# A change to a kernel

A Trainium2 kernel in Tile. Each change is traced through the code before it is run; then its result is given, and at the end why.

## The inputs

From the reference program:

~~~python
D_MODEL = 1024
BATCH = 1
SEQ = 512
DEPTH = 2
N_A_LAYERS = DEPTH // 2
N_B_LAYERS = DEPTH - N_A_LAYERS
EXPAND = 2
D_A = EXPAND * D_MODEL
POOL_WINDOWS = (2, 4, 8, 16)
N_POOL_GROUPS = len(POOL_WINDOWS)
POOL_GW = D_A // N_POOL_GROUPS
ATTN_PAIRS = ((128, 1), (512, 4), (2048, 16))
N_GROUPS = len(ATTN_PAIRS)
N_HEADS = 16
HEAD_DIM = D_MODEL // N_HEADS
D_B = N_HEADS * HEAD_DIM
BLK = 128
DN_ALPHA = (2 * DEPTH) ** 0.25
DN_BETA = (8 * DEPTH) ** -0.25
LN_EPS = 1e-5
NEG_INF = -1e30
DEPTH_2 = 1
MIX_W = 1024
CONV_K = 3
CONV_GROUPS = 8
HEAD_DIM_2 = 64
N_KV = 4
HPG = N_HEADS // N_KV
KV_W = N_KV * HEAD_DIM_2
L_CMP = 32
STRIDE_CMP = 16
CMP_HIDDEN = 128
L_SEL = 64
N_SEL_BLOCKS = 16
WINDOW = 512
Q_BLOCK = 16
CHUNK = 128
GM_GROUPS = 8
GM_GW = MIX_W // GM_GROUPS
N_BRANCH = 3
EPS = 1e-6
NEG = -1e30
A_OFF = 0
A_COLS = 4 * MIX_W
B_OFF = A_OFF + A_COLS
B_COLS = 2 * MIX_W + 6 * KV_W + 3 * N_HEADS
C_OFF = B_OFF + B_COLS
C_COLS = 3 * MIX_W
G_OFF = C_OFF + C_COLS
def setup_inputs(seed=0):
    out = dict(first_inputs(seed))
    for name, value in second_inputs(seed + 1).items():
        if name != "x":
            out[name + "_2"] = value
    for name, value in third_inputs(seed + 2).items():
        if name != "x":
            out[name + "_3"] = value
    return out
def setup_inputs(seed=0):
    import zlib
    import numpy as np
    out = dict(_drawn_inputs(seed))
    spreads = {}
    factors = {'norm2_w_3': 3.184}
    for name, (base, spread) in spreads.items():
        noise = np.random.default_rng([zlib.crc32(name.encode()), seed]).standard_normal(out[name].shape)
        drawn = base * np.exp(spread * noise) if base else spread * noise
        out[name] = __import__('jax').numpy.asarray(drawn.astype(out[name].dtype))
    for name, factor in factors.items():
        out[name] = (out[name] * factor).astype(out[name].dtype)
    return out
~~~

## The kernel

This version passes the check below. Parts that the changes do not touch are left out, as marked.

~~~python
import math
from contextlib import ExitStack
import numpy as np
import concourse.bass as bass
import concourse.tile as tile
from concourse import mybir
F32 = mybir.dt.float32
F32R = mybir.dt.float32r
I32 = mybir.dt.int32
U8 = mybir.dt.uint8
AF = mybir.ActivationFunctionType
ALU = mybir.AluOpType
AX = mybir.AxisListType
PSUM = bass.MemoryType.PSUM
P = 128
S = 512
D = 1024
NT = S // P
KT = D // P
ALPHA = 4.0 ** 0.25
LN_EPS = 1e-5
EPS = 1e-6
NEG = -1e30
POOL_W = (2, 4, 8, 16)
SLOPES_1 = [[2.0 ** (-8.0 * (g * 16 + h + 1) / 48) for h in range(16)] for g in range(3)]
# ... lines 26 to 34 left out
class K:
    def __init__(self, ctx, tc, I):
        self.tc, self.nc, self.I = tc, tc.nc, I
        self.tasks, self.cols = [], {}
        ep = ctx.enter_context
        self.const = ep(tc.tile_pool(name="const", bufs=1))
        self.wp = ep(tc.tile_pool(name="wp", bufs=3))
        self.big = ep(tc.tile_pool(name="big", bufs=6))
        self.wk = ep(tc.tile_pool(name="wk", bufs=2))
        self.sm = ep(tc.tile_pool(name="sm", bufs=3))
        self.mmp = ep(tc.tile_pool(name="mmp", bufs=3, space=PSUM))
        self.sp = ep(tc.tile_pool(name="sp", bufs=2, space=PSUM))
        self.tp = ep(tc.tile_pool(name="tp", bufs=2, space=PSUM))
        self.op = ep(tc.tile_pool(name="op", bufs=1, space=PSUM))
        self.dr = ep(tc.tile_pool(name="dr", bufs=1, space=bass.MemoryType.DRAM))
    def b16(self, dt=F32, shape=(P, KT, S), name="b"):
        return self.big.tile(list(shape), dt, name=name, tag="b16")
    def f(self, name, shape=(P, S), dt=F32):
        return self.wk.tile(list(shape), dt, name=name, tag="f", bufs=8)
    def qt(self, name, shape=(P, S), dt=F32):
        return self.wk.tile(list(shape), dt, name=name, tag="q", bufs=2)
    def a(self, name, shape=(P, S), dt=F32):
        return self.wk.tile(list(shape), dt, name=name, tag="a", bufs=6)
    def x4(self, name, shape=(P, D), dt=F32):
        return self.wk.tile(list(shape), dt, name=name, tag="x4", bufs=6)
    def small(self, shape, tag="sm", dt=F32, bufs=None):
        return self.sm.tile(list(shape), dt, name=tag, tag=tag, bufs=bufs)
    def mm(self, shape=(P, S), name="mm"):
        return self.mmp.tile(list(shape), F32, name=name, tag="mm")
    def ps_s(self, shape=(P, S)):
        return self.sp.tile(list(shape), F32, name="S", tag="S")
    def ps_t(self, shape=(P, NT, P)):
        return self.tp.tile(list(shape), F32, name="T", tag="T")
    def ps_o(self, shape=(P, S)):
        return self.op.tile(list(shape), F32, name="O", tag="O")
    def col(self, name, shape):
        t = self.const.tile(list(shape), F32, name=name)
# ... lines 72 to 78 stand in the diff
        t = self.x4("row", (P, n))
        self.nc.sync.dma_start(out=t, in_=bass.AP(tensor=ap.tensor, offset=ap.offset, ap=[[0, P], [1, n]]))
        return t
    def wraw(self, src, kt, n):
        r = self.wp.tile([P, kt, n], F32, name="wr", tag="wr", bufs=3)
        self.nc.sync.dma_start(out=r, in_=src)
        return r
    def w(self, src, kt, n=P):
        with self.tc.high_priority():
            r = self.wraw(src, kt, n)
            h = self.wp.tile([P, kt, n], F32R, name="wh", tag="wh")
            l = self.wp.tile([P, kt, n], F32R, name="wl", tag="wl")
            self.nc.scalar.activation(h, r, AF.Copy)
            self.nc.vector.tensor_sub(l, r, h.bitcast(F32))
        return h, l
    def split(self, hi, lo, src):
        self.nc.scalar.activation(hi, src, AF.Copy)
        self.nc.vector.tensor_sub(lo, src, hi.bitcast(F32))
    def prod_a(self, ps, w, x, kt, first=True, last=True, tok=slice(0, S), k0=0):
        mm = self.nc.tensor.matmul
        (wh, wl), (xh, xl) = w, x
        for k in range(kt):
            mm(ps, lhsT=wh[:, k], rhs=xh[:, k0 + k, tok], start=first and k == 0, stop=False)
            mm(ps, lhsT=wh[:, k], rhs=xl[:, k0 + k, tok], start=False, stop=False)
            mm(ps, lhsT=wl[:, k], rhs=xh[:, k0 + k, tok], start=False, stop=last and k == kt - 1)
    def form_a(self, src, x, kt=KT, tok=slice(0, S), n=P):
        w = self.w(src, kt, n)
        ps = self.mm((n, tok.stop - tok.start))
        self.prod_a(ps, w, x, kt, tok=tok)
        return ps
    def prod_b(self, ps, ws, x, sel, kts, k0=0, first=True, last=True):
# ... lines 110 to 127 left out
    def form_b(self, src, x, evac, sels, kts=(4, 4), k0w=0, k0x=0, pair=True):
        ws = self.w_b(src, k0w, kts)
        n = len(sels)
        i = 0
        while i < n:
            c = 2 if pair and i + 1 < n else 1
            ps = self.mm((P, c, 256))
            for j in range(c):
                self.prod_b(ps[:, j], ws, x, sels[i + j], kts, k0=k0x)
            evac(i, c, ps)
            i += c
    def rsqrt(self, v, n, mult, eps):
        nc = self.nc
        x = self.small((P, n), "rs_x")
        nc.vector.tensor_scalar(x, v, mult, eps, op0=ALU.mult, op1=ALU.add)
        y = self.small((P, n), "rs_y")
        s = self.small((P, n), "rs_s", I32)
        nc.vector.tensor_scalar(s, x.bitcast(I32), 1, None, op0=ALU.logical_shift_right)
        nc.vector.tensor_scalar(y.bitcast(I32), s, -1.0, float(0x5F3759DF), op0=ALU.mult, op1=ALU.add)
        a = self.small((P, n), "rs_a")
        for _ in range(3):
            nc.vector.tensor_mul(a, y, y)
            nc.vector.tensor_mul(a, a, x)
            nc.vector.tensor_scalar(a, a, -0.5, 1.5, op0=ALU.mult, op1=ALU.add)
            nc.vector.tensor_mul(y, y, a)
        return y
    def mean_rstd(self, halves, eps):
# ... lines 155 to 158 left out
        mv = self.small((P, 2), "mv")
        nc.vector.bn_aggr(mv, st)
        return mv[:, 0:1], self.rsqrt(mv[:, 1:2], 1, 1.0, eps)
    def bcast_tok(self, src, n=NT):
# ... lines 163 to 166 left out
    def ln_stats(self, st, j, y):
        t = self.ps_t()
        for n in range(NT):
            self.nc.tensor.transpose(t[:, n], y[:, n * P:(n + 1) * P], self.ident)
        for n in range(NT):
            self.nc.vector.bn_stats(st[:, n, j], t[:, n])
    def ln_end(self, st, eps):
        mv = self.small((P, NT, 2), "mv4", bufs=1)
        for n in range(NT):
            self.nc.vector.bn_aggr(mv[:, n], st[:, n])
        m = self.bcast_tok(mv[:, :, 0])
        return m, self.bcast_tok(self.rsqrt(mv[:, :, 1], NT, 1.0, eps))
    def rms_add(self, ps, j, x, kt=KT):
# ... lines 180 to 182 left out
        self.nc.tensor.matmul(ps, lhsT=self.ones, rhs=sq, start=j == 0, stop=j == kt - 1)
    def rms_end(self, ps, n=NT):
# ... lines 185 to 190 left out
    def modulate(self, j, x, r, A, B, dst):
        t = self.f("md")
        self.nc.vector.tensor_mul(t, x, r)
        self.nc.scalar.activation(t, t, AF.Identity, scale=A[:, j:j + 1], bias=B[:, j:j + 1])
        self.split(dst[0][:, j], dst[1][:, j], t)
# ... lines 196 to 226 left out
    def bg(self, n):
        for _ in range(n):
            if self.tasks:
                self.tasks.pop(0)()
# ... lines 231 to 235 left out
        self.ident = self.col("ident", (P, P))
# ... lines 237 to 242 left out
def block1(k, xT):
    nc, I = k.nc, k.I
    acc = k.b16(name="xT")
# ... lines 246 to 255 left out
    for half in range(2):
        z = None
        for g in (2 * half, 2 * half + 1):
# ... lines 259 to 280 left out
            for m in range(4):
                ps = k.form_a(I["w_in_a"][16 + 4 * g + m], x)
                sg = k.f("sg")
                nc.scalar.activation(sg, ps, AF.Silu)
                ps = k.form_a(I["w_grp_a"][g, m], (pg[:, 0], pg[:, 1]), kt=4)
                t = k.f("zt")
                nc.vector.scalar_tensor_tensor(t, ps, scale_a[:, 4 * g + m:4 * g + m + 1], sg, op0=ALU.mult, op1=ALU.mult)
                kk = 4 * (g % 2) + m
                k.split(z[0][:, kk], z[1][:, kk], t)
                k.bg(1)
        for j in range(8):
            ps = k.form_a(I["w_out_a"][j, :, 8 * half:8 * half + 8], z)
            a = acc[:, j]
            if half == 0:
                nc.vector.scalar_tensor_tensor(a, a, ALPHA, ps, op0=ALU.mult, op1=ALU.add)
            else:
                nc.vector.tensor_add(a, a, ps)
                k.ln_stats(st, j, a)
            k.bg(1)
    h1 = k.b16(F32R, name="h1h"), k.b16(F32R, name="h1l")
    mean, rstd = k.ln_end(st, LN_EPS)
    for j in range(8):
        a = acc[:, j]
        ln_apply(k, 0, j, a, mean, rstd)
        k.split(h1[0][:, j], h1[1][:, j], a)
    return acc, h1
def ln_apply(k, l, j, a, mean, rstd):
    nc = k.nc
    nc.vector.tensor_sub(a, a, mean)
    nc.vector.tensor_mul(a, a, rstd)
    nc.scalar.activation(a, a, AF.Identity, scale=k.vec("ln_g", l)[:, j:j + 1], bias=k.vec("ln_b", l)[:, j:j + 1])
def block1b(k, acc, h1, x2d, A, B):
    nc, I = k.nc, k.I
    accd = k.dr.tile([P, KT, S], F32, name="accd")
    for q in range(2):
        nc.scalar.dma_start(out=accd[:, 4 * q:4 * q + 4], in_=acc[:, 4 * q:4 * q + 4])
    ctx = ctx_steps(k)
# ... lines 318 to 325 stand in the diff
    M, L = (mgt[:, 11], mgt[:, 12]), (mgt[:, 13], mgt[:, 14])
    nat = [lambda t, kk, n=n: t[:, kk, n * P:(n + 1) * P] for n in range(NT)]
    perm = [lambda t, kk, n=n: t[:, kk, n:S:NT] for n in range(NT)]
    V = [None] * 3
    for j in range(8):
        if j % 2 == 0:
            for g in range(3):
                V[g] = k.x4(f"v{g}", (P, NT, 256))
                k.form_b(I["w_v"][4 * g + j // 2], h1,
                         lambda i, c, ps, g=g: nc.scalar.activation(V[g][:, i:i + c], ps, AF.Copy),
                         nat if g == 0 else perm)
        q, kk = [None] * 3, [None] * 3
        for g in range(3):
            for nm, dst, src in (("q", q, I["w_in_b"]), ("k", kk, I["w_k"])):
                ps = k.form_a(src[8 * g + j], h1)
                t = k.f("qk")
                o, i_ = (t, ps) if g == 0 else (t.rearrange("p (r i) -> p r i", r=NT), ps.rearrange("p (i r) -> p r i", r=NT))
                if nm == "q":
                    nc.scalar.activation(o, i_, AF.Copy, scale=0.125)
# ... lines 345 to 361 stand in the diff
                    pe = k.a("pe", (P, 2, 256))
                    blocks = []
                    for a in range(2):
                        n = 2 * n2 + a
                        qa = (q[0] if g == 0 else q[1])[r, n * P:(n + 1) * P]
                        c0 = 0
# ... lines 368 to 380 stand in the diff
                    tps = k.ps_t()
                    for a, b in blocks:
                        nc.tensor.transpose(tps[:, 2 * a + b], pe[:, a, b * P:(b + 1) * P], k.ident)
                    pt = k.a("pt", (P, NT, P))
                    b0 = 2 * blocks[0][0] + blocks[0][1]
                    if n2:
                        nc.scalar.activation(pt[:, b0:], tps[:, b0:], AF.Copy)
                    else:
# ... lines 389 to 403 stand in the diff
    sgt = k.b16(name="sgt")
    for j in range(8):
        ps = k.form_a(I["w_in_b"][24 + j], h1)
        nc.scalar.activation(sgt[:, j], ps, AF.Silu)
    acc = k.b16(name="acc1")
    for q in range(2):
        nc.sync.dma_start(out=acc[:, 4 * q:4 * q + 4], in_=accd[:, 4 * q:4 * q + 4])
    stp = mgt[:, 0:2].rearrange("p a b c -> p (a b c)").rearrange("p (a b) -> p a b", a=NT)
    nc.vector.tensor_copy(stp[:, :, :16], M[1])
    nc.vector.tensor_copy(stp[:, :, 16:], L[1])
    def permute(src, n, to_nat, tag):
        tps = k.ps_t((n, NT, P))
        for r in range(NT):
            nc.tensor.transpose(tps[:, r], src[:, r], k.ident)
        row = k.f("prow", (n, S))
        if to_nat:
            nc.vector.tensor_copy(row.rearrange("p (i r) -> p r i", r=NT), tps)
        else:
            nc.vector.tensor_copy(row.rearrange("p (r i) -> p r i", r=NT), tps.rearrange("p a b -> p (a b)").rearrange("p (i r) -> p r i", r=NT))
        tp2 = k.ps_t((P, NT, n))
        for r in range(NT):
            nc.tensor.transpose(tp2[:, r], row[:, r * P:(r + 1) * P], k.ident[:n, :n])
# ... lines 426 to 450 left out
    mg = k.b16(F32R, name="mgh"), k.b16(F32R, name="mgl")
    for j in range(8):
        t0, t1 = k.ps_t(), k.ps_t()
        for n in range(NT):
            nc.tensor.transpose(t0[:, n], O0[:, n, 2 * j:2 * j + 2].rearrange("p a b -> p (a b)"), k.ident)
        c = k.f("mc")
        nc.scalar.activation(c, t0.rearrange("p a b -> p (a b)"), AF.Copy)
        for n in range(NT):
            nc.tensor.transpose(t1[:, n], O1[:, n, 2 * j:2 * j + 2].rearrange("p a b -> p (a b)"), k.ident)
# ... lines 460 to 462 left out
        k.split(mg[0][:, j], mg[1][:, j], c)
    st = k.small((P, NT, 8, 6), "bst", bufs=1)
    for j in range(8):
        ps = k.form_a(I["w_out_b"][j], mg)
        a = acc[:, j]
        nc.vector.scalar_tensor_tensor(a, a, ALPHA, ps, op0=ALU.mult, op1=ALU.add)
        k.ln_stats(st, j, a)
    mean, rstd = k.ln_end(st, LN_EPS)
    ss = k.mm((1, S))
    for j in range(8):
        ln_apply(k, 1, j, acc[:, j], mean, rstd)
        nc.sync.dma_start(out=x2d[:, j], in_=acc[:, j])
        k.rms_add(ss, j, acc[:, j])
    r = k.rms_end(ss)
    h = k.b16(F32R, name="h2h"), k.b16(F32R, name="h2l")
    for j in range(8):
        k.modulate(j, acc[:, j], r, A, B, h)
    return h
def branch(k, i, y, hT, mT, js=range(8)):
    nc, I = k.nc, k.I
    for j in js:
        th = k.f("th")
        nc.scalar.activation(th, k.form_a(I["w_g2"][8 * i + j], hT), AF.Tanh, scale=0.5)
        ps = k.form_a(I["w_br"][i, j], y)
        if i == 0:
            nc.vector.scalar_tensor_tensor(mT[:, j], th, 1.0, ps, op0=ALU.add, op1=ALU.mult)
        else:
            nc.vector.scalar_tensor_tensor(th, th, 1.0, ps, op0=ALU.add, op1=ALU.mult)
            nc.gpsimd.tensor_add(mT[:, j], mT[:, j], th)
def branch_a(k, hT):
    nc, I = k.nc, k.I
    cw, cb = k.col("conv_w", (P, 8, 3)), k.col("conv_b", (P, 8))
    y = k.b16(F32R, name="yAh"), k.b16(F32R, name="yAl")
    m = []
    yield y, m
    for j in range(8):
        cg = k.f("cg")
        nc.scalar.activation(cg, k.form_a(I["w_a2"][8 + j], hT), AF.Copy)
        u = k.f("cu", (P, S + 2))
        nc.gpsimd.memset(u[:, :2], 0.0)
        nc.vector.tensor_mul(u[:, 2:], cg, k.form_a(I["w_a2"][16 + j], hT))
        c = k.f("cc")
        nc.vector.tensor_scalar(c, u[:, :S], cw[:, j, 0:1], cb[:, j:j + 1], op0=ALU.mult, op1=ALU.add)
        nc.vector.scalar_tensor_tensor(c, u[:, 1:S + 1], cw[:, j, 1:2], c, op0=ALU.mult, op1=ALU.add)
        nc.vector.scalar_tensor_tensor(c, u[:, 2:], cw[:, j, 2:3], c, op0=ALU.mult, op1=ALU.add)
# ... lines 508 to 513 left out
    m.append(k.b16(name="mT"))
# ... lines 515 to 517 left out
def block2(k, hT, x2d, x3d):
    nc, I = k.nc, k.I
    nat = [lambda t, kk, n=n: t[:, kk, n * P:(n + 1) * P] for n in range(NT)]
# ... lines 521 to 524 left out
    kcmp = k.const.tile([P, 2, 2, 32], F32, name="kcmp")
    nc.gpsimd.memset(kcmp, 0.0)
    vbd = k.const.tile([64, 2, 2, 64], F32, name="vbd")
    nc.gpsimd.memset(vbd, 0.0)
    for nm in ("k", "v"):
        kg = k.b16(shape=(P, 16, 125), name="kg")
        nc.sync.dma_start(out=kg[:, :, 124], in_=I["pos_c" + nm])
        for tl in range(2):
            ps = k.form_a(I["w_c" + nm][tl], hT)
            for hf in range(2):
                hh = 2 * tl + hf
                v = ps[64 * hf:64 * hf + 64].rearrange("p (j m b) -> p b m j", m=8, b=2)
                for b in range(2):
                    for mh in range(2):
                        o = kg[64 * b:64 * b + 64, 8 * mh:8 * mh + 8, 31 * hh:31 * hh + 31]
                        i_ = v[:, b, :, mh:mh + 31]
                        if mh:
                            nc.vector.tensor_copy(o, i_)
                        else:
                            nc.scalar.activation(o, i_, AF.Copy)
        ph = k.mm((P, 125))
        for q in range(4):
            w1 = k.wraw(I[f"w_c{nm}1"][:, 4 * q:4 * q + 4], 4, P)
            for m in range(4):
                mm_i = 4 * q + m
# ... lines 550 to 560 stand in the diff
            pk = pk.rearrange("p (a b j) -> p a b j", a=2, b=2)
            for par in range(2):
# ... lines 563 to 569 stand in the diff
                nc.tensor.matmul(pv, lhsT=hs[:, 2 * kp:2 * kp + 2].rearrange("p a b -> p (a b)"), rhs=w2, start=True, stop=True)
                for i in range(2):
                    nc.vector.tensor_copy(vbd[32 * i:32 * i + 32, kp, i], pv[32 * i:32 * i + 32])
    KK, VV = [], []
    for b in range(2):
        t = k.x4("ks", (P, 2, S))
        for tl in range(2):
            nc.scalar.activation(t[:, tl], k.form_a(I["w_ks"][2 * b + tl], hT), AF.Copy)
        KK.append(t)
    for b in range(2):
        t = k.x4("vs", (P, NT, 256))
        k.form_b(I["w_vs"][b], hT, lambda i, c, ps, t=t: nc.vector.tensor_copy(t[:, i:i + c], ps), nat)
        VV.append(t)
    ps = k.form_a(I["w_gl"], hT, n=48)
    gt = k.f("gt", (48, S))
    nc.scalar.activation(gt, ps, AF.Copy)
# ... lines 586 to 592 stand in the diff
    ON = k.b16(shape=(P, NT, 16, 64), name="ON")
    fill = branch_a(k, hT)
    yA, mA = next(fill)
    for kp in range(2):
        for i in range(4):
            q = k.qt("q")
            nc.scalar.activation(q, k.form_a(I["w_q2"][4 * kp + i], hT), AF.Copy, scale=0.125)
            hs = slice(8 * kp + i, 8 * kp + i + 5, 4)
            sps = k.ps_s((P, NT, 2, 32))
            for n in range(NT):
                nc.tensor.matmul(sps[:, n].rearrange("p a b -> p (a b)"), lhsT=q[:, n * P:(n + 1) * P],
                                 rhs=kcmp[:, kp].rearrange("p a b -> p (a b)"), start=True, stop=True)
            sb = k.a("sb", (P, NT, 2, 32))
            for par in range(2):
                nc.vector.scalar_tensor_tensor(sb[:, :, par], RC, SLOPES_2[8 * kp + 4 * par + i], sps[:, :, par], op0=ALU.mult, op1=ALU.add)
            m = k.small((P, NT, 2), "cm")
            nc.vector.tensor_reduce(m, sb, axis=AX.X, op=ALU.max)
            nc.vector.tensor_sub(sb, sb, m[:, :, :, None].to_broadcast([P, NT, 2, 32]))
            pe = k.a("pe", (P, NT, 2, 32))
            nc.scalar.activation(pe, sb, AF.Exp)
            l = k.small((P, NT, 2), "cl")
            nc.vector.tensor_reduce(l, pe, axis=AX.X, op=ALU.add)
            nc.vector.reciprocal(l, l)
            nc.vector.tensor_mul(l, l, gN[:, :, hs, 0])
            nc.vector.tensor_scalar(l[:, 0], l[:, 0], vc0, None, op0=ALU.mult)
            tps = k.ps_t((64, NT, P))
            for n in range(NT):
                nc.tensor.transpose(tps[:, n], pe[:, n].rearrange("p a b -> p (a b)"), k.ident)
            pt = k.a("pt", (64, NT, P))
            nc.scalar.activation(pt, tps, AF.Copy)
            po = k.ps_o((P, NT, 2, 64))
# ... lines 624 to 626 left out
            for par in range(2):
# ... lines 628 to 630 left out
                B = k.f("B")
                nc.gpsimd.tensor_scalar(B, RS, SLOPES_2[h], 0.0, op0=ALU.mult, op1=ALU.add)
                po = k.ps_o((P, NT, 2, 64))
                lt = k.small((P, NT, 2), "lt")
                for n in range(NT):
                    W = (n + 1) * P
                    for b in range(2):
                        sps = k.ps_s((P, W))
                        nc.tensor.matmul(sps, lhsT=q[rr, n * P:(n + 1) * P], rhs=KK[b][rr, kp, :W], start=True, stop=True)
                        sb = k.a("sb", (P, W))
# ... lines 641 to 645 left out
                        tps = k.ps_t((P, n + 1, P))
                        for c in range(n + 1):
                            nc.tensor.transpose(tps[:, c], pe[:, c * P:(c + 1) * P], k.ident)
                        pt = k.a("pt", (P, n + 1, P))
# ... lines 650 to 667 left out
    for j in range(8):
        z = k.f("cz")
        nc.scalar.activation(z, k.form_a(I["w_z2"][j], hT), AF.Silu)
        tps = k.ps_t()
# ... lines 672 to 683 left out
    def evac(i, c, ps, cc):
        nc.scalar.activation(vN[:, i:i + c, cc * 256:(cc + 1) * 256], ps, AF.Gelu_apprx_tanh)
        if cc == 3:
            for n in range(i, i + c):
                a = vN[:, n]
                mean, rstd = k.mean_rstd([a[:, :512], a[:, 512:]], EPS)
# ... lines 690 to 692 left out
    for cc in range(4):
        k.form_b(I["w_v2"][cc], hT, lambda i, c, ps, cc=cc: evac(i, c, ps, cc), nat)
    y = k.b16(F32R, name="yCh"), k.b16(F32R, name="yCl")
    for j in range(8):
# ... lines 697 to 700 left out
        sps = k.ps_s((P, NT, P))
# ... lines 702 to 709 left out
    mo = k.b16(F32R, name="moh"), k.b16(F32R, name="mol")
    for j in range(8):
        nc.scalar.activation(mo[0][:, j], mT[:, j], AF.Copy, scale=0.5)
        nc.vector.scalar_tensor_tensor(mo[1][:, j], mT[:, j], 0.5, mo[0][:, j].bitcast(F32), op0=ALU.mult, op1=ALU.subtract)
    res = k.b16(name="x2r")
    for q in range(4):
        nc.sync.dma_start(out=res[:, 2 * q:2 * q + 2], in_=x2d[:, 2 * q:2 * q + 2])
    acc = k.b16(name="acc2")
    ss = k.ps_o((1, S))
    for j in range(8):
        ps = k.form_a(I["w_out2"][j], mo)
        nc.scalar.activation(acc[:, j], ps, AF.Copy)
        k.rms_add(ss, j, acc[:, j])
    r = k.rms_end(ss)
    ss = k.ps_o((1, S))
    g = k.cols["G2"]
    for j in range(8):
        a = acc[:, j]
        nc.vector.tensor_mul(a, a, r)
        nc.vector.scalar_tensor_tensor(a, a, g[:, j:j + 1], res[:, j], op0=ALU.mult, op1=ALU.add)
        nc.sync.dma_start(out=x3d[:, j], in_=a)
        k.rms_add(ss, j, a)
    r = k.rms_end(ss)
    h = k.b16(F32R, name="h3h"), k.b16(F32R, name="h3l")
# ... lines 734 to 749 stand in the diff
    k.ctxd = k.dr.tile([P, 8, 2, P], F32, name="ctxd")
    A, B = k.cols["Ac"], k.cols["Bc"]
    hc = k.b16(F32R, shape=(P, 2, KT, CT), name="hc")
    x = (hc[:, 0], hc[:, 1])
    ss = k.mm((1, CT))
    for q in range(4):
        t = k.f("ctx", (P, 2, CT))
        nc.sync.dma_start(out=t, in_=I["ctx"][:, 2 * q:2 * q + 2])
# ... lines 758 to 760 left out
    for q in range(4):
        t = k.f("ctx", (P, 2, CT))
        nc.sync.dma_start(out=t, in_=I["ctx"][:, 2 * q:2 * q + 2])
        nc.vector.tensor_mul(t, t, r[:, None, :].to_broadcast([P, 2, CT]))
        for j in range(2):
            c = 2 * q + j
            nc.scalar.activation(t[:, j], t[:, j], AF.Identity, scale=A[:, c:c + 1], bias=B[:, c:c + 1])
        k.split(x[0][:, 2 * q:2 * q + 2], x[1][:, 2 * q:2 * q + 2], t)
    yield
    vc = k.b16(shape=(P, 2, D), name="vc")
    sels = [lambda t, kk, n=n: t[:, kk, n * P:(n + 1) * P] for n in range(2)]
    for cc in range(4):
        k.form_b(I["w_i3"][cc], x, lambda i, c, ps, cc=cc: nc.scalar.activation(vc[:, i:i + c, cc * 256:(cc + 1) * 256], ps, AF.Copy), sels)
        yield
    for h in range(8):
# ... lines 776 to 791 stand in the diff
                nc.tensor.transpose(tps[:, 2 * d + c], kk[:, d, c * P:(c + 1) * P], k.ident)
        kn = nl.rearrange("p d (c i) -> p (d c) i", i=P)
        nc.vector.tensor_copy(kn, tps)
        po = k.ps_o((P, 2, P))
        for d in range(2):
            for c in range(2):
                nc.tensor.matmul(po[:, d], lhsT=kn[:, 2 * d + c], rhs=vc[:, c, h * P:(h + 1) * P], start=c == 0, stop=c == 1)
        st = kk[:, 0].rearrange("p (d i) -> p d i", i=P)
        nc.scalar.activation(st, po, AF.Copy)
        nc.sync.dma_start(out=k.ctxd[:, h], in_=st)
# ... lines 802 to 870 stand in the diff
    nc.sync.dma_start(out=SS[:, 1, NT - 1], in_=k.ctxd[:, h, 1])
    for d in range(2):
# ... lines 873 to 879 stand in the diff
        for c in cs:
            nc.tensor.matmul(ps[:, c], lhsT=kn[:, c], rhs=V[:, c, hv], start=True, stop=True)
        for c in cs:
            o = c + 1 if d == 0 else c - 1
            nc.vector.scalar_tensor_tensor(SS[:, d, o], SS[:, d, c], dec[:, d, c:c + 1], ps[:, c], op0=ALU.mult, op1=ALU.add)
    po = k.ps_o((P, NT, P))
    for c in range(NT):
        cs = slice(c * P, (c + 1) * P)
        nc.tensor.matmul(po[:, c], lhsT=A[:, c], rhs=V[:, c, hv], start=True, stop=False)
        nc.tensor.matmul(po[:, c], lhsT=QI[:, 0, cs], rhs=SS[:, 0, c], start=False, stop=False)
        nc.tensor.matmul(po[:, c], lhsT=QI[:, 1, cs], rhs=SS[:, 1, c], start=False, stop=True)
    ss = k.small((P, NT), "ss4")
    o = k.f("o3", (P, NT, P))
    for c in range(NT):
        nc.scalar.activation(o[:, c], po[:, c], AF.Square, accum_out=ss[:, c:c + 1])
    r = k.rsqrt(ss, NT, 1.0 / P, EPS)
    nc.vector.tensor_mul(o, po, r[:, :, None].to_broadcast([P, NT, P]))
    sg = k.f("sg3")
    nc.scalar.activation(sg, k.form_a(I["w_gg3"][h], hT), AF.Silu)
    tps = k.ps_t()
    for c in range(NT):
        nc.tensor.transpose(tps[:, c], o[:, c], k.ident)
    nc.vector.scalar_tensor_tensor(sg, tps.rearrange("p a b -> p (a b)"), gnw, sg, op0=ALU.mult, op1=ALU.mult)
    k.split(y[0][:, h], y[1][:, h], sg)
def block3(k, hT, x3d, out):
    nc, I = k.nc, k.I
    nat = [lambda t, kk, n=n: t[:, kk, n * P:(n + 1) * P] for n in range(NT)]
    rst = k.wk.tile([P, S], F32, name="rst", tag="cR", bufs=1)
    nc.sync.dma_start(out=rst, in_=I["rst"])
    masks = k.const.tile([P, len(LEVELS) + 2, P], U8, name="masks")
    mf = k.x4("mf", (P, len(LEVELS) + 2, P))
    nc.sync.dma_start(out=mf, in_=I["masks"])
    nc.vector.tensor_copy(masks, mf)
    gnw = k.col("gnw", (P, 1))
# ... lines 914 to 974 stand in the diff
        nc.scalar.activation(mo[0][:, j], yT[:, j], AF.Copy, scale=0.5)
        nc.vector.scalar_tensor_tensor(mo[1][:, j], yT[:, j], 0.5, mo[0][:, j].bitcast(F32), op0=ALU.mult, op1=ALU.subtract)
    res = k.b16(name="x3r")
    for q in range(4):
        nc.sync.dma_start(out=res[:, 2 * q:2 * q + 2], in_=x3d[:, 2 * q:2 * q + 2])
    ss = k.ps_o((1, S))
    g = k.cols["gt1"]
    for j in range(8):
        ps = k.form_a(I["w_out3"][j], mo)
        nc.vector.scalar_tensor_tensor(res[:, j], ps, g[:, j:j + 1], res[:, j], op0=ALU.mult, op1=ALU.add)
        k.rms_add(ss, j, res[:, j])
    r = k.rms_end(ss)
    h2 = k.b16(F32R, name="h4h"), k.b16(F32R, name="h4l")
    for j in range(8):
        k.modulate(j, res[:, j], r, k.cols["A4"], k.cols["B4"], h2)
    fw, fb = k.colb("fdw", (P, NF, 9)), k.col("fdb", (P, NF))
    g, fin = k.cols["gt2"], k.vec("final_w")
    acc = k.b16(name="acc3")
    ss = k.ps_o((1, S))
    for c0 in range(0, NF, 4):
        nk = min(4, NF - c0)
        ft = k.b16(F32R, shape=(P, 2, 4, S), name="ft")
        for jj in range(nk):
            j = c0 + jj
# ... lines 999 to 1010 left out
        for j in range(8):
# ... lines 1012 to 1017 left out
            if c0 + nk == NF:
                nc.vector.scalar_tensor_tensor(a, a, g[:, j:j + 1], res[:, j], op0=ALU.mult, op1=ALU.add)
                k.rms_add(ss, j, a)
    r = k.rms_end(ss)
    for j in range(8):
        a = acc[:, j]
        nc.vector.scalar_tensor_tensor(a, a, fin[:, j:j + 1], r, op0=ALU.mult, op1=ALU.mult)
        nc.sync.dma_start(out=out[:, j], in_=a)
def body(tc, I, out):
    nc = tc.nc
    with ExitStack() as ctx:
        k = K(ctx, tc, I)
        k.setup()
        x2d = k.dr.tile([P, KT, S], F32, name="x2d")
        x3d = k.dr.tile([P, KT, S], F32, name="x3d")
        c2, c3, cc3 = (k.sc[:, i] for i in range(3))
        for n, i, c, g in (("Bc", 0, cc3, None), ("Ac", 1, cc3, ("norm1_w",))):
            k.add_vec(n, "w_mod", "b_mod", i, c, g, g is not None)
        k.add_vec("B2", "w_ada", "b_ada", 0, c2)
        k.add_vec("A2", "w_ada", "b_ada", 1, c2, ("g_pre",), True)
        k.add_vec("G2", "w_ada", "b_ada", 2, c2, ("g_post",))
        k.add_vec("B3", "w_mod", "b_mod", 0, c3)
        k.add_vec("A3", "w_mod", "b_mod", 1, c3, ("norm1_w",), True)
        k.add_vec("gt1", "w_mod", "b_mod", 2, c3)
        k.add_vec("B4", "w_mod", "b_mod", 3, c3)
        k.add_vec("A4", "w_mod", "b_mod", 4, c3, ("norm2_w",), True)
        k.add_vec("gt2", "w_mod", "b_mod", 5, c3)
        acc, h1 = block1(k, I["xT"])
        h2 = block1b(k, acc, h1, x2d, k.cols["A2"], k.cols["B2"])
        h3 = block2(k, h2, x2d, x3d)
        block3(k, h3, x3d, out)
def pack_a(w):
    k, n = w.shape
    return w.reshape(k // P, P, n // P, P).transpose(2, 1, 0, 3)
def pack_b(w):
    k, n = w.shape
    return w.reshape(k // P, P, n // 256, 256).transpose(2, 1, 0, 3)
def pack_c(w):
    k, n = w.shape
    return w.reshape(k // P, P, n // S, S).transpose(2, 1, 0, 3)
def cols(v):
    return v.reshape(-1, P).T
def constants():
    f = np.float32
    p = np.arange(P)[:, None]
    out = {"ident": np.eye(P, dtype=f), "invcnt": np.repeat((1.0 / np.arange(1, 17, dtype=f))[None], P, 0)}
# ... lines 1064 to 1152 left out
    I = {n[3:]: nc.dram_tensor(n, v.shape, mybir.dt.from_np(v.dtype), kind="ExternalInput").ap() for n, v in arrays.items()}
# ... lines 1154 to 1158 left out
~~~

## The check

Each version is built for the chip and then run in the instruction-level simulator with its race detector on. The run must end, and the outputs must be finite and agree with the reference within bounds. A version can fail by a data race, a semaphore race, a deadlock, NaN or inf, wrong values, a read of memory that it has not written, or a refusal by the build. The simulator fills memory that was never written with NaN and refuses most reads of bytes that still belong to an earlier tile. Tile gives a tile its slot at its first write; tiles of one tag take their slots in the order in which the code first writes them, while other ready work may be reordered; a deadlock over slots is found when the kernel is built. The race detector takes semaphore waits and drains, with what follows from them, as order. Queue order serves between TensorE's matmuls and transposes, except in the row-tile case below; on another engine it does not order a compute instruction's write after an earlier compute instruction's read, whatever the distance. It also counts as data races, when nothing orders them, two engines on one PSUM bank and 32-partition quadrant, reads included; two matmuls from different row tiles of one tiling mode into one bank and quadrant; and two Pool instructions in which different Q7 cores both read or both write the same 16 partitions, the cores being counted from each operand's start partition. A wait on an engine's compute instruction covers its earlier compute instructions. Most reads of SBUF or PSUM bytes last written under another tensor's name are refused, padding included.

## Change 1, to the kernel above

~~~diff
--- before.py
+++ after.py
@@ -72,7 +72,7 @@
         self.nc.sync.dma_start(out=t, in_=self.I[name])
         return t
     def colb(self, name, shape):
-        t = self.wk.tile(list(shape), F32, name=name, tag="B", bufs=5)
+        t = self.wk.tile(list(shape), F32, name=name, tag="B", bufs=4)
         self.nc.sync.dma_start(out=t, in_=self.I[name])
         return t
     def row(self, ap, n=D):
@@ -318,8 +318,6 @@
     next(ctx)
     R = k.wk.tile([P, 4, P], F32, name="R", tag="cR", bufs=1)
     nc.sync.dma_start(out=R, in_=I["R"])
-    R0 = R[:, 0:2].rearrange("p a b -> p (a b)")
-    R12 = R[:, 2:4]
     O0 = k.b16(shape=(P, NT, 16, 64), name="O0")
     O1 = k.b16(shape=(P, NT, 16, 64), name="O1")
     mgt = k.x4("mgt", (P, 16, NT, 16))
@@ -345,17 +343,16 @@
                 else:
                     nc.vector.tensor_copy(o, i_)
                 dst[g] = t
-        for hh in range(2):
-            h = 2 * j + hh
-            r = slice(64 * hh, 64 * hh + 64)
-            B0 = k.wk.tile([P, 256], F32, name="B", tag="B", bufs=5)
-            nc.gpsimd.tensor_scalar(B0, R0, SLOPES_1[0][h], None, op0=ALU.mult)
-            B1 = k.wk.tile([P, 2, P], F32, name="B", tag="B", bufs=5)
-            for i in range(2):
-                nc.gpsimd.tensor_scalar(B1[:, i], R12[:, i], SLOPES_1[1 + i][h], None, op0=ALU.mult)
+        for g in range(2):
             po = k.ps_o((P, 2, NT, 64))
-            hv = (h % 4) * 64
-            for g in range(2):
+            for hh in range(2):
+                h = 2 * j + hh
+                r = slice(64 * hh, 64 * hh + 64)
+                hv = (h % 4) * 64
+                B = k.wk.tile([P, 2, P], F32, name="B", tag="B", bufs=4)
+                for i in range(2):
+                    nc.gpsimd.tensor_scalar(B[:, i], R[:, 2 * g + i], SLOPES_1[g + (i if g else 0)][h], 0.0, op0=ALU.mult, op1=ALU.add)
+                B = B.rearrange("p a b -> p (a b)")
                 for n2 in range(2):
                     sps = k.ps_s((P, 2, 256))
                     sb = k.a("sb", (P, 2, 256))
@@ -368,13 +365,11 @@
                         if g == 0:
                             c0 = P if n == 0 else 0
                             nc.tensor.matmul(sps[:, a, c0:], lhsT=qa, rhs=kk[0][r, (n - 1) * P + c0:(n + 1) * P], start=True, stop=True)
-                            Bt = B0
                         else:
                             nc.tensor.matmul(sps[:, a, :P], lhsT=qa, rhs=kk[1][r, n * P:(n + 1) * P], start=True, stop=True)
                             nc.tensor.matmul(sps[:, a, P:], lhsT=q[2][r, n * P:(n + 1) * P], rhs=kk[2][r, n * P:(n + 1) * P], start=True, stop=True)
-                            Bt = B1.rearrange("p a b -> p (a b)")
                         m = M[g][:, n, h:h + 1]
-                        nc.vector.tensor_tensor_reduce(out=sb[:, a, c0:], in0=sps[:, a, c0:], in1=Bt[:, c0:], scale=-1.0, scalar=3e38,
+                        nc.vector.tensor_tensor_reduce(out=sb[:, a, c0:], in0=sps[:, a, c0:], in1=B[:, c0:], scale=-1.0, scalar=3e38,
                                                        op0=ALU.add, op1=ALU.min, accum_out=m)
                         nc.scalar.activation(pe[:, a, c0:], sb[:, a, c0:], AF.Exp, bias=m, scale=-1.0, accum_out=L[g][:, n, h:h + 1])
                         blocks += [(a, b) for b in range(c0 // P, 2)]
@@ -389,15 +384,15 @@
                         nc.vector.tensor_copy(pt[:, b0:], tps[:, b0:])
                     for a, b in blocks:
                         n = 2 * n2 + a
-                        if g == 0:
-                            rhs = V[0][:, n - 1 + b, hv:hv + 64]
-                        else:
-                            rhs = V[1 + b][:, n, hv:hv + 64]
+                        rhs = (V[0][:, n - 1 + b, hv:hv + 64] if g == 0 else V[1 + b][:, n, hv:hv + 64])
                         first = b == 0 or (g == 0 and n == 0)
-                        nc.tensor.matmul(po[:, g, n], lhsT=pt[:, 2 * a + b], rhs=rhs, start=first, stop=b == 1)
-            nc.vector.tensor_copy(O0[:, :, h], po[:, 0])
-            nc.scalar.activation(O1[:, :, h], po[:, 1], AF.Copy)
-            k.bg(4)
+                        nc.tensor.matmul(po[:, hh, n], lhsT=pt[:, 2 * a + b], rhs=rhs, start=first, stop=b == 1)
+                k.bg(2)
+            o = (O0, O1)[g][:, :, 2 * j:2 * j + 2].rearrange("p n h d -> p h n d")
+            if g == 0:
+                nc.vector.tensor_copy(o, po)
+            else:
+                nc.scalar.activation(o, po, AF.Copy)
             next(ctx, None)
     for _ in ctx:
         pass
@@ -550,11 +545,11 @@
                 nc.tensor.matmul(ph, lhsT=w1[:, m], rhs=kg[:, mm_i], start=mm_i == 0, stop=mm_i == 15)
         pb = k.small((P, 1), "pb", bufs=2)
         nc.vector.tensor_copy(pb, ph[:, 124:125])
-        hs = k.wk.tile([P, 4, 32], F32, name="hs", tag="B", bufs=5)
+        hs = k.wk.tile([P, 4, 32], F32, name="hs", tag="B", bufs=4)
         nc.vector.memset(hs, 0.0)
         nc.scalar.activation(hs[:, :, :31], ph[:, :124].rearrange("p (h j) -> p h j", h=4), AF.Silu, bias=pb)
         if nm == "k":
-            w2 = k.wk.tile([P, P], F32, name="w2", tag="B", bufs=5)
+            w2 = k.wk.tile([P, P], F32, name="w2", tag="B", bufs=4)
             nc.sync.dma_start(out=w2, in_=I["w_ck2"])
             pk = k.mm((P, P))
             nc.tensor.matmul(pk, lhsT=w2, rhs=hs.rearrange("p a b -> p (a b)"), start=True, stop=True)
@@ -563,7 +558,7 @@
                 rr = slice(64 * par, 64 * par + 64)
                 nc.vector.tensor_copy(kcmp[rr, :, par], pk[rr, :, par])
         else:
-            w2 = k.wk.tile([P, 64], F32, name="w2", tag="B", bufs=5)
+            w2 = k.wk.tile([P, 64], F32, name="w2", tag="B", bufs=4)
             nc.sync.dma_start(out=w2, in_=I["w_cv2"])
             for kp in range(2):
                 pv = k.mm((64, 64))
@@ -586,7 +581,7 @@
     tps = k.ps_t((P, NT, 48))
     for n in range(NT):
         nc.tensor.transpose(tps[:, n], gt[:, n * P:(n + 1) * P], k.ident[:48, :48])
-    gN = k.wk.tile([P, NT, 16, 3], F32, name="gN", tag="B", bufs=5)
+    gN = k.wk.tile([P, NT, 16, 3], F32, name="gN", tag="B", bufs=4)
     gv = gN.rearrange("p n h b -> p n (h b)")
     nc.scalar.activation(gv, tps, AF.Tanh, scale=0.5)
     nc.vector.tensor_scalar(gv, gv, 0.5, 0.5, op0=ALU.mult, op1=ALU.add)
@@ -734,16 +729,14 @@
     for j in range(8):
         k.modulate(j, acc[:, j], r, k.cols["A3"], k.cols["B3"], h)
     return h
-def decay(k, ps2, kk, sp):
+def decay(k, ps2, t, sp, tp=None):
     nc = k.nc
     for d in range(2):
-        nc.vector.tensor_scalar(kk[:, d], ps2[d], -40.0, None, op0=ALU.max)
-    nc.scalar.activation(sp, kk, AF.Exp, scale=-1.0)
+        nc.vector.tensor_scalar(t[:, d], ps2[d], -40.0, None, op0=ALU.max)
+    nc.scalar.activation(sp, t, AF.Exp, scale=-1.0)
     nc.scalar.activation(sp, sp, AF.Ln, bias=1.0)
-    nc.gpsimd.tensor_add(kk, kk, sp)
-    nc.scalar.activation(kk, kk, AF.Exp, scale=-1.0)
+    nc.vector.tensor_add(t, t, sp)
     nc.vector.tensor_scalar(sp, sp, LOG_G_MIN, None, op0=ALU.min)
-    return kk, sp
 def ctx_steps(k):
     nc, I = k.nc, k.I
     CT = 256
@@ -776,16 +769,17 @@
         pf = k.form_a(I["w_f3"][h], x, tok=slice(0, CT))
         pb = k.form_a(I["w_f3"][8 + h], x, tok=slice(0, CT))
         w = k.x4("cx", (P, 4, CT))
-        kk, nl = decay(k, (pf, pb), w[:, :2], w[:, 2:])
+        kk, nl = w[:, :2], w[:, 2:]
+        decay(k, (pf, pb), kk, nl)
         one = k.ones.to_broadcast([P, CT])
         for d in range(2):
             nc.vector.tensor_tensor_scan(nl[:, d], one, nl[:, d], 0.0, op0=ALU.mult, op1=ALU.add)
         e = k.small((P, 1), "pe_c")
         nc.vector.tensor_scalar(e, nl[:, 0, CT - 1:CT], -1.0, None, op0=ALU.mult)
-        nc.scalar.activation(nl[:, 0], nl[:, 0], AF.Exp, bias=e)
-        nc.scalar.activation(nl[:, 1], nl[:, 1], AF.Exp, scale=-1.0)
-        nc.vector.tensor_mul(kk[:, 0], kk[:, 0], nl[:, 0])
-        nc.vector.tensor_mul(kk[:, 1, 1:], kk[:, 1, 1:], nl[:, 1, :CT - 1])
+        nc.vector.tensor_sub(kk[:, 0], nl[:, 0], kk[:, 0])
+        nc.vector.tensor_add(kk[:, 1, 1:], nl[:, 1, :CT - 1], kk[:, 1, 1:])
+        nc.scalar.activation(kk[:, 0], kk[:, 0], AF.Exp, bias=e)
+        nc.scalar.activation(kk[:, 1], kk[:, 1], AF.Exp, scale=-1.0)
         tps = k.ps_t()
         for d in range(2):
             for c in range(2):
@@ -802,69 +796,65 @@
         yield
 LEVELS = (128, 64, 32, 16, 8)
 DIAG = 4
-def gla_head(k, h, hT, V, rst, masks, gnw, DB, y):
+def gla_head(k, h, hT, V, R, rst, masks, gnw, DB, y):
     nc, I = k.nc, k.I
     pf = k.form_a(I["w_f3"][h], hT)
     pb = k.form_a(I["w_f3"][8 + h], hT)
-    kk, nl = decay(k, (pf, pb), k.x4("kk", (P, 2, S)), k.x4("sp", (P, 2, S)))
+    t, nl = k.x4("kk", (P, 2, S)), k.x4("sp", (P, 2, S))
+    decay(k, (pf, pb), t, nl)
     q = k.f("q3")
     nc.scalar.activation(q, k.form_a(I["w_q3"][h], hT), AF.Copy)
-    pp = k.x4("pp", (P, 2, S))
+    pp = R[:, 1::2]
     nc.vector.tensor_tensor_scan(pp[:, 0], rst, nl[:, 0], 0.0, op0=ALU.mult, op1=ALU.add)
     nc.vector.memset(pp[:, 1, 0:1], 0.0)
     nc.vector.tensor_tensor_scan(pp[:, 1, 1:], nl[:, 1, :S - 1], rst[:, 1:], 0.0, op0=ALU.add, op1=ALU.mult)
+    nc.vector.tensor_sub(R[:, 0], R[:, 1], t[:, 0])
+    nc.vector.tensor_add(R[:, 2], R[:, 3], t[:, 1])
     dd = k.x4("dd", (P, 2, S))
     b8 = lambda t: t.rearrange("p (b l) -> p b l", l=DIAG)
     pm = [b8(pp[:, d])[:, :, DIAG // 2:DIAG // 2 + 1].to_broadcast([P, S // DIAG, DIAG]) for d in range(2)]
     nc.vector.tensor_sub(b8(dd[:, 0]), b8(pp[:, 0]), pm[0])
-    nc.gpsimd.tensor_sub(b8(dd[:, 1]), pm[1], b8(pp[:, 1]))
-    QD, KD = k.x4("QD", (P, 2, S)), k.x4("KD", (P, 2, S))
+    nc.vector.tensor_sub(b8(dd[:, 1]), pm[1], b8(pp[:, 1]))
+    QD = k.x4("QD", (P, 2, S))
     nc.scalar.activation(QD, dd, AF.Exp, scale=-1.0)
-    nc.scalar.activation(KD, dd, AF.Exp)
     nc.vector.tensor_mul(QD, QD, q[:, None, :].to_broadcast([P, 2, S]))
-    nc.gpsimd.tensor_mul(KD, KD, kk)
+    nc.vector.tensor_sub(dd, dd, t)
+    nc.scalar.activation(dd, dd, AF.Exp)
     for d in range(2):
         ps = k.ps_s((P, NT, P))
         for c in range(NT):
-            nc.tensor.matmul(ps[:, c], lhsT=KD[:, d, c * P:(c + 1) * P], rhs=QD[:, d, c * P:(c + 1) * P], start=True, stop=True)
+            nc.tensor.matmul(ps[:, c], lhsT=dd[:, d, c * P:(c + 1) * P], rhs=QD[:, d, c * P:(c + 1) * P], start=True, stop=True)
         nc.vector.copy_predicated(DB[:, d], masks[:, len(LEVELS) + d:len(LEVELS) + d + 1, :].to_broadcast([P, NT, P]), ps)
     A = k.f("A", (P, NT, P))
     nc.vector.tensor_add(A, DB[:, 0], DB[:, 1])
     for li, L in enumerate(LEVELS):
         hl, nb = L // 2, S // L
         E = k.x4("E", (P, 2, S))
-        ev = E.rearrange("p d (b l) -> p (d b) l", l=L)
-        pv = pp.rearrange("p d (b l) -> p (d b) l", l=L)
-        pm = pv[:, :, hl:hl + 1].to_broadcast([P, 2 * nb, hl])
-        nc.vector.tensor_sub(ev[:, :, :hl], pm, pv[:, :, :hl])
-        nc.gpsimd.tensor_sub(ev[:, :, hl:], pv[:, :, hl:], pm)
+        rv, ev = (t.rearrange("p d (b l) -> p d b l", l=L) for t in (R, E))
+        mid = lambda a: a[:, :, :, hl:hl + 1].to_broadcast([P, 2, nb, hl])
+        nc.vector.tensor_sub(ev[:, :, :, :hl], mid(rv[:, 1::2]), rv[:, 0::3, :, :hl])
+        nc.vector.tensor_sub(ev[:, :, :, hl:], rv[:, 2:0:-1, :, hl:], mid(rv[:, 3::-2]))
         nc.scalar.activation(E, E, AF.Exp, scale=-1.0)
-        KS, QM = k.a("KS"), k.a("QM")
-        b3 = lambda t: t.rearrange("p (b l) -> p b l", l=L)
-        nc.gpsimd.tensor_mul(b3(KS)[:, :, :hl], b3(kk[:, 0])[:, :, :hl], ev[:, :nb, :hl])
-        nc.vector.tensor_mul(b3(KS)[:, :, hl:], b3(kk[:, 1])[:, :, hl:], ev[:, nb:, hl:])
-        nc.gpsimd.tensor_mul(b3(QM)[:, :, :hl], b3(q)[:, :, :hl], ev[:, nb:, :hl])
-        nc.vector.tensor_mul(b3(QM)[:, :, hl:], b3(q)[:, :, hl:], ev[:, :nb, hl:])
+        nc.vector.tensor_mul(E[:, 1], E[:, 1], q)
         ps = k.ps_s((P, NT, P))
         for c in range(NT):
-            nc.tensor.matmul(ps[:, c], lhsT=KS[:, c * P:(c + 1) * P], rhs=QM[:, c * P:(c + 1) * P], start=True, stop=True)
+            nc.tensor.matmul(ps[:, c], lhsT=E[:, 0, c * P:(c + 1) * P], rhs=E[:, 1, c * P:(c + 1) * P], start=True, stop=True)
         nc.vector.copy_predicated(A, masks[:, li:li + 1, :].to_broadcast([P, NT, P]), ps)
     tot = k.small((P, 2, NT), "tot")
     c4 = lambda t: t.rearrange("p (c i) -> p c i", i=P)
-    nc.vector.tensor_copy(tot[:, 0], c4(pp[:, 0])[:, :, P - 1])
-    nc.vector.tensor_add(tot[:, 1], c4(pp[:, 1])[:, :, P - 1], c4(nl[:, 1])[:, :, P - 1])
-    dd = k.x4("dd", (P, 2, S))
-    for d in range(2):
-        nc.vector.tensor_sub(c4(dd[:, d]), tot[:, d, :, None].to_broadcast([P, NT, P]), c4(pp[:, d]))
+    nc.vector.tensor_scalar(tot[:, 0], c4(pp[:, 0])[:, :, P - 1], -1.0, None, op0=ALU.mult)
+    nc.vector.scalar_tensor_tensor(tot[:, 1], c4(pp[:, 1])[:, :, P - 1], -1.0, c4(nl[:, 1])[:, :, P - 1], op0=ALU.mult, op1=ALU.subtract)
     dec = k.small((P, 2, NT), "dec")
-    nc.scalar.activation(dec, tot, AF.Exp, scale=-1.0)
-    QI = k.x4("QI", (P, 2, S))
+    nc.scalar.activation(dec, tot, AF.Exp)
+    QI, KI = k.x4("QI", (P, 2, S)), k.x4("KI", (P, 2, S))
     nc.scalar.activation(QI[:, 0], pp[:, 0], AF.Exp, scale=-1.0)
-    nc.scalar.activation(QI[:, 1], dd[:, 1], AF.Exp, scale=-1.0)
-    nc.scalar.activation(dd[:, 0], dd[:, 0], AF.Exp, scale=-1.0)
-    nc.scalar.activation(dd[:, 1], pp[:, 1], AF.Exp, scale=-1.0)
-    nc.gpsimd.tensor_mul(QI, QI, q[:, None, :].to_broadcast([P, 2, S]))
-    nc.vector.tensor_mul(dd, dd, kk)
+    for c in range(NT):
+        cs = slice(c * P, (c + 1) * P)
+        nc.scalar.activation(QI[:, 1, cs], pp[:, 1, cs], AF.Exp, bias=tot[:, 1, c:c + 1])
+        if c < NT - 1:
+            nc.scalar.activation(KI[:, 0, cs], R[:, 0, cs], AF.Exp, bias=tot[:, 0, c:c + 1])
+    nc.scalar.activation(KI[:, 1, P:], R[:, 2, P:], AF.Exp, scale=-1.0)
+    nc.vector.tensor_mul(QI, QI, q[:, None, :].to_broadcast([P, 2, S]))
     SS = k.x4("SS", (P, 2, NT, P))
     hv = slice(h * P, (h + 1) * P)
     nc.sync.dma_start(out=SS[:, 0, 0], in_=k.ctxd[:, h, 0])
@@ -873,7 +863,7 @@
         tps = k.ps_t()
         cs = (0, 1, 2) if d == 0 else (3, 2, 1)
         for c in cs:
-            nc.tensor.transpose(tps[:, c], dd[:, d, c * P:(c + 1) * P], k.ident)
+            nc.tensor.transpose(tps[:, c], KI[:, d, c * P:(c + 1) * P], k.ident)
         kn = k.f("kn", (P, NT, P))
         nc.scalar.activation(kn[:, min(cs):max(cs) + 1], tps[:, min(cs):max(cs) + 1], AF.Copy)
         ps = k.ps_s((P, NT, P))
@@ -914,61 +904,47 @@
     dww, dwb = k.colb("dww", (P, 8, 31)), k.col("dwb", (P, 8))
     clw, clb = k.col("clw", (P, 8)), k.col("clb", (P, 8))
     nc.vector.tensor_scalar(dww, dww, 0.5, None, op0=ALU.mult)
-    cy = k.b16(name="cy")
-    bst = k.wk.tile([P, NT, 8, 6], F32, name="bst", tag="B", bufs=5)
-    for j in range(8):
+    V = k.b16(shape=(P, NT, D), name="V3")
+    for cc in range(4):
+        k.form_b(I["w_i3"][cc], hT, lambda i, c, ps, cc=cc: nc.scalar.activation(V[:, i:i + c, cc * 256:(cc + 1) * 256], ps, AF.Copy), nat)
+    cyd = k.dr.tile([P, KT, S], F32, name="cyd")
+    bst = k.small((P, NT, 8, 6), "bst", bufs=1)
+    DB = k.const.tile([P, 2, NT, P], F32, name="DB")
+    nc.gpsimd.memset(DB, 0.0)
+    R = k.b16(shape=(P, 2, 4, S), name="R3")
+    y = k.b16(F32R, name="yhgh"), k.b16(F32R, name="yhgl")
+    for j in range(8):
+        gla_head(k, j, hT, V, R[:, j % 2], rst, masks, gnw, DB, y)
         th = k.f("th")
         nc.scalar.activation(th, k.form_a(I["w_cvb"][j], hT), AF.Tanh, scale=0.5)
         u = k.f("uc", (P, S + 30))
         nc.gpsimd.memset(u[:, :15], 0.0)
         nc.gpsimd.memset(u[:, S + 15:], 0.0)
         nc.vector.scalar_tensor_tensor(u[:, 15:S + 15], th, 1.0, k.form_a(I["w_cva"][j], hT), op0=ALU.add, op1=ALU.mult)
-        c = cy[:, j]
+        c = k.f("cy")
         nc.vector.tensor_scalar(c, u[:, :S], dww[:, j, 0:1], dwb[:, j:j + 1], op0=ALU.mult, op1=ALU.add)
         for t in range(1, 31):
             nc.vector.scalar_tensor_tensor(c, u[:, t:t + S], dww[:, j, t:t + 1], c, op0=ALU.mult, op1=ALU.add)
-        tps = k.ps_t()
-        for n in range(NT):
-            nc.tensor.transpose(tps[:, n], c[:, n * P:(n + 1) * P], k.ident)
-        for n in range(NT):
-            nc.vector.bn_stats(bst[:, n, j], tps[:, n])
-    V = k.b16(shape=(P, NT, D), name="V3")
-    for cc in range(4):
-        k.form_b(I["w_i3"][cc], hT, lambda i, c, ps, cc=cc: nc.scalar.activation(V[:, i:i + c, cc * 256:(cc + 1) * 256], ps, AF.Copy), nat)
-    mv = k.small((P, NT, 2), "mv4", bufs=1)
-    for n in range(NT):
-        nc.vector.bn_aggr(mv[:, n], bst[:, n])
-    rs = k.rsqrt(mv[:, :, 1], NT, 1.0, EPS)
-    bc = []
-    for src in (mv[:, :, 0], rs):
-        tps = k.ps_t()
-        for n in range(NT):
-            nc.tensor.transpose(tps[:, n], src[:, n:n + 1].to_broadcast([P, P]), k.ident)
-        t = k.f("bcs")
-        nc.scalar.activation(t, tps.rearrange("p a b -> p (a b)"), AF.Copy)
-        bc.append(t)
+        k.ln_stats(bst, j, c)
+        nc.sync.dma_start(out=cyd[:, j], in_=c)
+    yT = k.b16(name="yT")
+    for j in range(8):
+        th = k.f("th")
+        nc.scalar.activation(th, k.form_a(I["w_ghg"][j], hT), AF.Tanh, scale=0.5)
+        nc.vector.scalar_tensor_tensor(yT[:, j], th, 1.0, k.form_a(I["w_hg_out"][j], y), op0=ALU.add, op1=ALU.mult)
+    mean, rstd = k.ln_end(bst, EPS)
     y = k.b16(F32R, name="ycvh"), k.b16(F32R, name="ycvl")
     for j in range(8):
-        c = cy[:, j]
-        nc.vector.tensor_sub(c, c, bc[0])
-        nc.gpsimd.tensor_mul(c, c, bc[1])
-        t = k.f("cs")
-        nc.scalar.activation(t, c, AF.Silu, scale=clw[:, j:j + 1], bias=clb[:, j:j + 1])
-        k.split(y[0][:, j], y[1][:, j], t)
-    yT = k.b16(name="yT")
+        c = k.f("cy")
+        nc.sync.dma_start(out=c, in_=cyd[:, j])
+        nc.vector.tensor_sub(c, c, mean)
+        nc.vector.tensor_mul(c, c, rstd)
+        nc.scalar.activation(c, c, AF.Silu, scale=clw[:, j:j + 1], bias=clb[:, j:j + 1])
+        k.split(y[0][:, j], y[1][:, j], c)
     for j in range(8):
         th = k.f("th")
         nc.scalar.activation(th, k.form_a(I["w_gcv"][j], hT), AF.Tanh, scale=0.5)
-        nc.vector.scalar_tensor_tensor(yT[:, j], th, 1.0, k.form_a(I["w_cv_out"][j], y), op0=ALU.add, op1=ALU.mult)
-    DB = k.const.tile([P, 2, NT, P], F32, name="DB")
-    nc.gpsimd.memset(DB, 0.0)
-    y = k.b16(F32R, name="yhgh"), k.b16(F32R, name="yhgl")
-    for h in range(8):
-        gla_head(k, h, hT, V, rst, masks, gnw, DB, y)
-    for j in range(8):
-        th = k.f("th")
-        nc.scalar.activation(th, k.form_a(I["w_ghg"][j], hT), AF.Tanh, scale=0.5)
-        nc.vector.scalar_tensor_tensor(th, th, 1.0, k.form_a(I["w_hg_out"][j], y), op0=ALU.add, op1=ALU.mult)
+        nc.vector.scalar_tensor_tensor(th, th, 1.0, k.form_a(I["w_cv_out"][j], y), op0=ALU.add, op1=ALU.mult)
         nc.gpsimd.tensor_add(yT[:, j], yT[:, j], th)
     mo = k.b16(F32R, name="y3h"), k.b16(F32R, name="y3l")
     for j in range(8):
~~~

### Trace

1. The hunks in order.
 - `colb`: tag "B" goes from bufs=5 to 4.
 - block1b, top: the views `R0` and `R12` go.
 - block1b, attention: the loops become g then hh. One `po` now holds both heads of one g. The bias tiles `B0`/`B1` become one tile named `B`, with its gpsimd operands rewritten.
 - block1b, inner loop: the reduce reads `B`. `po` is indexed `[:, hh, n]`, `k.bg(2)` sits inside hh, and evacuation is one copy per g.
 - block2: `hs`, `w2` and `gN` take bufs=4.
 - `decay`: it returns the exponent in `t`, no longer exp(-t).
 - `ctx_steps`: sums before one Exp.
 - `gla_head`: R holds four rows, `KI` is new (tag x4), and KS/QM go.
 - block3: GLA and convolution share one loop. `cyd` is a DRAM buffer, `bst` moves to the sm pool, and R3 is a new b16 tile.

2. Tag "B", bufs=4. The bias tiles of block1b are [P,2,P], 1024 bytes, one per (g, hh), four per j. Each is read by four `tensor_tensor_reduce` (n=0..3) and then normally dies. Block2 holds `gN`, with `hs`/`w2` before it. Block3 prints `dww` and later `fdw`. No printed point holds more than four. Other holders may be in omitted lines. Nothing printed makes a cycle.

3. Bias values. g=0: `R[:, 0]` and `R[:, 1]`, slope `SLOPES_1[0 + 0]`, equal to the old `B0`. g=1: `R[:, 2]` with `SLOPES_1[1]` and `R[:, 3]` with `SLOPES_1[2]`, equal to the old `B1`. The added `0.0`, `op1=ALU.add` changes nothing numerically. GpSimd touches SBUF only. The attention bias is right.

4. `po` [P,2,NT,64] is 512 fp32, one bank. Does a start clear a neighbour's pending sum? The Trainium skill (PSUM) says a first matmul clears the bits of the whole bank over the quadrants written, data untouched. For g=0, n=0 the only block is (0,1), with first=True. For n=1, (1,0) starts and (1,1) accumulates directly after. The hh=1 groups start only after those of hh=0 have closed. Each pair is adjacent, so no open sum loses its bits.

5. Evacuation: `O0[:, :, 2j:2j+2].rearrange("p n h d -> p h n d")` is [P,2,4,64], matching `po`. j=0 fills heads 0,1; j=7 fills 14,15. Closed.

6. `k.bg(2)` now runs while `po` is open. The count per j is 2*2*2 = 8, formerly 2*4 = 8. Would a task that takes tag "O" (one slot) block? The task bodies are left out, so nothing is concluded. `next(ctx, None)`, whose steps do take `ps_o`, stays after the evacuation, twice per j as before.

7. Names. The function is `def block1b(k, acc, h1, x2d, A, B)`, and `body` passes `k.cols["A2"], k.cols["B2"]`. Inside the j loop the change writes `B = k.wk.tile([P, 2, P], ...)` and `B = B.rearrange("p a b -> p (a b)")`. Is the parameter used afterwards? The last loop of the function is `k.modulate(j, acc[:, j], r, A, B, h)`. The old code used `B0`, `B1` and `Bt`, which left the parameter alone. Now `B` there is the [P,256] view of the last attention bias: j=7, g=1, hh=1, h=15. No printed line restores it.

8. What `modulate` then reads: `bias=B[:, j:j + 1]`, columns 0..7 of that view, a legal [P,1] operand. These are `R[:, 2]` times `SLOPES_1[1][15]` = 2^(-8*32/48) = 2^-5.33, about 0.0248. Is the tile still alive? The later read is a tracked access, so its release moves to after it. The next printed "B" writer is `hs` in block2, later in order. The bytes are therefore written and owned, so there is no stale read and no printed slot cycle. The AdaLN shift B2 of all 1024 channels of `h2` is replaced by distances times a slope, so the result is certainly wrong.

9. Finite or not? Lines that build `R` are left out. The printed attention has no mask besides `in1=B[...]`: scores plus bias go straight into the reduce and the Exp, yet g=1 multiplies whole 128x128 diagonal blocks. The causal mask must lie in `R`, and must survive a slope as small as 2^-8. The file's mask constant is `NEG = -1e30`. With partition = query and column = key, column j masks partitions p < j: 0+1+...+7 = 28 channels. With that constant their bias is about -2.5e28.

10. Downstream: `split` carries -2.5e28 as a finite number. Block2 projects it: with weights of order 0.03, q and the keys reach roughly 1e27. The score matmuls `lhsT=q..., rhs=kcmp` and `rhs=KK` multiply two such values, about 1e54, past fp32's 3.4e38. `nc.vector.tensor_mul(u[:, 2:], cg, k.form_a(...))` does the same. Inf arises, and `tensor_sub(sb, sb, m)` with equal infs gives NaN. A much milder mask in `R` would leave finite wrong values instead.

11. `decay` and `ctx_steps`. t = clamp(f) + softplus(-f), the old kk being exp(-t). kk0 = exp(nl0 - t0 - end) equals the old product. kk1 from column 1 is exp(-(nl + t)) and column 0 is exp(-t). Both match.

12. `gla_head`: R0 = pp0 - t0, R1 = pp0, R2 = pp1 + t1, R3 = pp1. The first half of E is mid(R1)-R0 and mid(R3)-R3; the second is R2-mid(R3) and R1-mid(R1), from `2:0:-1` and `3::-2`. After Exp(-x) these are the old KS and, times q, QM. Each view has three free dims. tot is negated and `dec` drops its scale, which agrees. `KI[:, 0]` is written for c=0..2 and `KI[:, 1, P:]` for c=1..3, exactly the transposed `cs`.

13. Block3 b16 slots: h3 pair, V3, R3 and yhg pair make six. yT takes a slot freed by V3 or R3 after the last `gla_head`. The ycv pair follows as the other one and the yhg pair free, and y3 after hT. No cycle. `cyd` is written and then read under the same tile, so that order is tracked.

14. Weighing: the rebinding of `B` in block1b is certain on every schedule and corrupts `h2`. The printed lines show no build fault, race or slot cycle before it. The mask inside the stray bias makes overflow in block2 the likely first symptom, with finite wrong values as the alternative if the mask in `R` is small. The forecast is NaN or inf.

Verdict before the run: it produces NaN or inf (chance of passing: 3 in 100).

### Result

The version produced NaN or inf.

~~~text
NonfiniteError: S_10001 has 15872 nonfinite elements, 96.875%
~~~

## Trying a fix

Steps 7 to 10 found this fault. `S_10001` fits block2's compressed scores: `sps[:, :, par]` holds 128*4*32 = 16384 values, and 31 of each 32 columns are written keys, giving 15872, or 96.875%. Column 31 stays zero in `kcmp`. Block1b's parameter `B` must survive.

~~~diff
--- before.py
+++ after.py
@@ -350,8 +350,8 @@
                 r = slice(64 * hh, 64 * hh + 64)
                 hv = (h % 4) * 64
-                B = k.wk.tile([P, 2, P], F32, name="B", tag="B", bufs=4)
+                Bt = k.wk.tile([P, 2, P], F32, name="B", tag="B", bufs=4)
                 for i in range(2):
-                    nc.gpsimd.tensor_scalar(B[:, i], R[:, 2 * g + i], SLOPES_1[g + (i if g else 0)][h], 0.0, op0=ALU.mult, op1=ALU.add)
-                B = B.rearrange("p a b -> p (a b)")
+                    nc.gpsimd.tensor_scalar(Bt[:, i], R[:, 2 * g + i], SLOPES_1[g + (i if g else 0)][h], 0.0, op0=ALU.mult, op1=ALU.add)
+                Bt = Bt.rearrange("p a b -> p (a b)")
                 for n2 in range(2):
                     sps = k.ps_s((P, 2, 256))
@@ -370,5 +370,5 @@
                             nc.tensor.matmul(sps[:, a, P:], lhsT=q[2][r, n * P:(n + 1) * P], rhs=kk[2][r, n * P:(n + 1) * P], start=True, stop=True)
                         m = M[g][:, n, h:h + 1]
-                        nc.vector.tensor_tensor_reduce(out=sb[:, a, c0:], in0=sps[:, a, c0:], in1=B[:, c0:], scale=-1.0, scalar=3e38,
+                        nc.vector.tensor_tensor_reduce(out=sb[:, a, c0:], in0=sps[:, a, c0:], in1=Bt[:, c0:], scale=-1.0, scalar=3e38,
                                                        op0=ALU.add, op1=ALU.min, accum_out=m)
                         nc.scalar.activation(pe[:, a, c0:], sb[:, a, c0:], AF.Exp, bias=m, scale=-1.0, accum_out=L[g][:, n, h:h + 1])
~~~

With the bias held in `Bt`, `modulate` reads the AdaLN shift again, so `h2` and the block2 scores return to ordinary size. Tile count, tag and shape are unchanged, and the last bias tile is released earlier. The risk left is a fault that the NaN hid in block2 or block3, above all in the rewritten `gla_head`. Its algebra and the b16 and x4 slots hold when recounted, so a pass is likely. Chance of passing: 88 in 100.

The patched version passed the check.

The run confirms that the patch cures the fault: `modulate` reads the caller's shift again. It was not run on a chip. It adds no order and gives up no part of the change. The rewritten `gla_head` passed only together with the rest. One phrase in the try is false: "31 of each 32 columns are written keys". The copy `kcmp[rr, :, par], pk[rr, :, par]` writes all 32, the last with zeros.

## Why change 1 failed

The deciding rule is Python name binding, and it comes from the code: an assignment inside a function rebinds its parameter for each later use. The previous kernel was protected by the names `B0`, `B1` and `Bt`. Tile tracks tiles and their bytes, not the meaning of a name, so a live operand of legal shape raised no complaint. A chip would run the same wrong operand, so it is harmed too.

The trace in hindsight. Step 7 decided it, by following `B` to the final `modulate`. Step 8's slope recounts: exponent -8*32/48 = -5.33, about 0.0248. Step 10 named the `rhs=kcmp` score matmul, where the 31-of-32 pattern points.

Step 13 is false in "y3 after hT": with the h3 pair, `yT` and the ycv pair holding five of six slots, `y3h` takes the free one, and only `y3l` needs a release. No cycle follows either way.

Steps 9 and 10 rested on a guess: the mask in `R`, the 28 channels and the 1e27 sizes are not printed. The result settles their doubt between overflow and finite wrong values, but not those figures. Step 6 left the background tasks open; the patched version keeps `k.bg(2)` and passed.

To carry over. When a change renames or adds a local variable in a function, be it a tile, a view or anything else, check the new name against the parameters and every later use in that function. A live tile of legal shape passes the memory checks and still supplies the wrong operand.
